# A change to a kernel

A Trainium2 kernel in raw Bass. Each change is traced through the code before it is run; then its result is given, and at the end why.

## The inputs

From the reference program:

~~~python
D_MODEL = 1024
BATCH = 1
SEQ = 256
DEPTH = 2
N_MIXERS = 3
CHUNK = 128
Q_BLOCK = 128
NORM_EPS = 1e-6
MEM_TOKENS = 256
MEM_HEADS = 4
MEM_HEAD_DIM = 128
MEM_WIDTH = MEM_HEADS * MEM_HEAD_DIM
GM_GROUPS = 8
GM_GROUP_DIM = 128
GM_WIDTH = GM_GROUPS * GM_GROUP_DIM
MLA_HEADS = 8
MLA_NOPE = 128
MLA_ROPE = 64
MLA_V = 128
MLA_Q_LORA = 768
MLA_KV_LORA = 256
ROPE_THETA = 10000.0
ML_HEADS = 4
ML_DV = 256
ML_DK = 128
CONV_K = 4
FF_DENSE = 2816
N_EXPERTS = 8
TOP_K = 2
FF_EXPERT = 1792
kernel_name = 'hybrid_gmlp_mla_mlstm_memory_moe_trunk'
~~~

The reference program's inputs, by name, type and shape:

~~~text
x: float32 [1, 256, 1024]
mem: float32 [1, 256, 1024]
positions: int32 [1, 256]
attn_norm: float32 [2, 1024]
mem_norm: float32 [2, 1024]
w_mem_kv: float32 [2, 1024, 1024]
ffn_norm: float32 [2, 1024]
final_norm: float32 [1024]
gm_w_in: float32 [1, 1024, 2560]
gm_v_norm: float32 [1, 1024]
gm_w_s: float32 [1, 8, 128, 128]
gm_b_s: float32 [1, 8, 128]
gm_w_out: float32 [1, 1536, 1024]
mla_w_in: float32 [1, 1024, 1600]
mla_q_norm: float32 [1, 768]
mla_w_uq: float32 [1, 768, 1536]
mla_kv_norm: float32 [1, 256]
mla_w_ukv: float32 [1, 256, 2048]
mla_w_out: float32 [1, 1536, 1024]
ml_w_in: float32 [0, 1024, 3592]
ml_conv_w: float32 [0, 4, 1024]
ml_conv_b: float32 [0, 1024]
ml_gate_b: float32 [0, 8]
ml_h_norm: float32 [0, 1024]
ml_w_out: float32 [0, 1536, 1024]
ff_w_gate: float32 [1, 1024, 2816]
ff_w_up: float32 [1, 1024, 2816]
ff_w_down: float32 [1, 2816, 1024]
moe_w_router: float32 [1, 1024, 8]
moe_b_router: float32 [1, 8]
moe_w_gate: float32 [1, 8, 1024, 1792]
moe_w_up: float32 [1, 8, 1024, 1792]
moe_w_down: float32 [1, 8, 1792, 1024]
~~~

## The kernel

This version passes the check below. Parts that the changes do not touch are left out, as marked.

~~~python
import numpy as np
import concourse.bass as bass
from concourse import mybir
from contextlib import ExitStack
F32 = mybir.dt.float32
F32R = mybir.dt.float32r
I32 = mybir.dt.int32
ALU = mybir.AluOpType
ACT = mybir.ActivationFunctionType
AX = mybir.AxisListType
P = 128
D = 1024
SEQ = 256
NT = SEQ // P
KD = D // P
# ... lines 16 to 27 left out
E = 8
# ... lines 29 to 35 left out
NEG = -1e30
# ... lines 37 to 39 left out
BLOCKS = 2 * E + 2
# ... lines 41 to 44 left out
UNIT = 3584
RAW, SPLIT = 3, 2
# ... lines 47 to 51 left out
        part = float(np.floor(m * 512) / 512 * 2.0 ** int(e))
# ... lines 53 to 55 left out
def build(nc, x, mem, positions, attn_norm, mem_norm, w_mem_kv, ffn_norm, final_norm,
# ... lines 57 to 92 left out
    for h0, n_heads, c0, c1 in ((0, HEADS, NOPE, QK), (0, 4, 0, NOPE), (4, 4, 0, NOPE)):
        units.append((by_head[:, :, h0:h0 + n_heads, c0:c1], QL // P, n_heads * (c1 - c0)))
    U_UQ = [U_QR + 1, U_QR + 2]
    U_UKV = [add(mla_w_ukv[0], 0, KVL // P, c * 1024, 1024) for c in range(2)]
    U_O1 = add_out(mla_w_out[0])
    U_OUT = (U_O0, U_O1)
    U_MOE = len(units)
# ... lines 100 to 104 left out
    def bounds(u):
        k, n = shape_of(u)
        if u < U_FINE:
            return (0, k * n // 2, k * n)
        if u >= U_MOE:
            return tuple(UNIT * i // FINE for i in range(FINE + 1))
        first = [UNIT // 2 * i // (FINE // 2) for i in range(FINE // 2)]
        rest = k * n - UNIT // 2
        return (*first, *(UNIT // 2 + rest * i // (FINE // 2) for i in range(FINE // 2 + 1)))
    def n_pieces(u, it=0):
# ... lines 115 to 117 left out
        for name, count in jobs:
# ... lines 119 to 121 left out
    A_OF = numbered(("q0", 2), ("gv0", 1), ("k0", 2), ("v0", 1), ("gv1", 1), ("gu", 2), ("mix", 2),
# ... lines 123 to 127 left out
    A_V = [A_OF["v0"], A_OF["v1"]]
    A_GV, A_GU = (A_OF["gv0"], A_OF["gv1"]), A_OF["gu"]
    A_MIX = A_OF["mix"]
    A_OUT = [A_OF["out0"], A_OF["out1"]]
    A_FF = [A_OF["ff0"], A_OF["ff1"]]
    A_C = A_OF["c"]
    A_UQ = A_OF["uq"]
    A_UKV = A_OF["ukv"]
    A_RT = A_OF["router"]
    A_MOE = A_OF["experts"]
    T_OF = numbered(("x0", 4), ("mem0", 4), ("ws", 2), ("att0", 8), ("u", 4), ("fn0", 4),
# ... lines 139 to 143 left out
    T_FN = [T_OF["fn0"], T_OF["fn1"]]
    T_FH = [T_OF["fh0"], T_OF["fh1"]]
    T_C, T_ROPE = T_OF["c"], T_OF["rope"]
    T_MOE = T_OF["experts"]
    S_MEM = [0, 4]
    S_LAT = 8
    S_MOE = 14
    slots = nc.dram_tensor("slots", (BLOCKS, P, D), F32, kind="Internal").ap()
    slot_rows = slots.rearrange("b p d -> (b p) d")
    XN_OF = numbered(("x0", 4), ("mem0", 2), ("fn0", 4), ("mem1", 2), ("x1", 4), ("fn1", 4), ("final", NT))
    N_MEM, N_X, N_FN, N_CQ, N_CKV, N_FINAL = (0, 3), (1, 4), (2, 7), 5, 6, 8
# ... lines 155 to 164 left out
        def t_out(self, g):
            return self.t0 + 2 * g + 2 if g < self.n - 1 else self.last_out
    ctx = ExitStack()
    with ctx:
        def sb(name, shape, dt=F32):
            return ctx.enter_context(nc.sbuf_tensor(name, shape, dt))
        def sem(name):
            return ctx.enter_context(nc.semaphore(name))
        raw = sb("raw", [P, RAW * UNIT])
        hi = sb("hi", [P, SPLIT * UNIT], F32R)
        lo = sb("lo", [P, SPLIT * UNIT], F32R)
        xT = [sb(f"xT_{s}", [P, CAT * SEQ], F32R) for s in ("hi", "lo")]
        wk = [sb(f"wk_{s}", [P, 3072], F32R) for s in ("hi", "lo")]
        sel = sb("sel", [P, NT * P], F32R)
# ... lines 179 to 183 left out
        GB1 = sb("GB1", [P, D])
# ... lines 185 to 189 left out
        ones = sb("ones", [P, P])
        tri = sb("tri", [P, P])
        tris = sb("tris", [P, P])
# ... lines 193 to 198 left out
        ssum = sb("ssum", [P, 9, 2])
        rstd = sb("rstd", [P, 9, 2])
# ... lines 201 to 203 left out
        gbs = sb("gbs", [P, NG])
        mx = sb("mx", [P, 14, 4])
        nb = sb("nb", [P, 14, 4])
        den = sb("den", [P, 14, 4])
# ... lines 208 to 214 stand in the diff
        nround = sb("nround", [P, 1], I32)
        slot_of = sb("slot_of", [P, NT, E])
        slot_last = sb("slot_last", [P, NT])
        gate_last = sb("gate_last", [P, NT])
        gate_row = sb("gate_row", [P, 2, NT])
        rowf = sb("rowf", [P, 2, 2, NT])
        row_kept = sb("row_kept", [P, 2, NT], I32)
        row_to = sb("row_to", [P, 2, NT], I32)
        row_from = sb("row_from", [P, 2, NT], I32)
        A = [[ctx.enter_context(nc.psum_tensor(f"A{p}{t}", [P, 512], F32)) for t in range(2)]
             for p in range(2)]
        T = [ctx.enter_context(nc.psum_tensor(f"T{b}", [P, 512], F32)) for b in range(2)]
        S = [ctx.enter_context(nc.psum_tensor(f"S{b}", [P, 512], F32)) for b in range(2)]
# ... lines 228 to 232 left out
        used = sem("used")
        t_done, s_done = sem("t_done"), sem("s_done")
        mixed_done, route_mm, scat_done = sem("mixed_done"), sem("route_mm"), sem("scat_done")
        a_free = [sem(f"a_free{i}") for i in range(2)]
        t_free = [sem(f"t_free{i}") for i in range(2)]
# ... lines 238 to 241 left out
        gb1_in, gb2_in = sem("gb1_in"), sem("gb2_in")
        gbs_in, rope_in, rout_in, mem2_in = sem("gbs_in"), sem("rope_in"), sem("rout_in"), sem("mem2_in")
        consts, ones_set, gain_spread = sem("consts"), sem("ones_set"), sem("gain_spread")
        ssum_done = sem("ssum_done")
        rstd_done = sem("rstd_done")
        pool_step = sem("pool_step")
        xn_done = sem("xn_done")
# ... lines 249 to 252 left out
        rope_ang, rope_cs, rope_done = sem("rope_ang"), sem("rope_cs"), sem("rope_done")
        kr_copied = sem("kr_copied")
        c_ready = sem("c_ready")
# ... lines 256 to 263 stand in the diff
        xs_hi, xs_done = sem("xs_hi"), sem("xs_done")
        act_step = sem("act_step")
        dve_step = sem("dve_step")
        out_done = sem("out_done")
        block = ctx.enter_context(nc.Block())
        xTv = [a[:, :].rearrange("p (k s) -> p k s", s=SEQ) for a in xT]
# ... lines 270 to 272 left out
        xs = [a[:, 0:NT * D].rearrange("p (t d) -> p t d", t=NT) for a in wk]
        ys = [a[:, NT * D:NT * D + D] for a in wk]
        xrow, yrow = R1[:, 0:D], R1[:, D:2 * D]
        xn = R1[:, :].rearrange("p (t d) -> p t d", t=NT)
# ... lines 277 to 281 left out
        xnT = R2[:, :].rearrange("p (k s) -> p k s", k=KD)
# ... lines 283 to 295 left out
        iota = R3[:, 3072:3072 + P]
        sel_end = kr[:, 0].rearrange("p t s -> p (t s)")
        rows_n = R2[:, :].rearrange("p (t d) -> p t d", t=NT)
# ... lines 299 to 302 left out
        junk, junk_v, junk_end = R3[:, 3072:4096], R3[:, 2048:3072], R1[:, D:2 * D]
# ... lines 304 to 309 left out
        def part(ring, u, kk, c0, n):
            at = (u % SPLIT) * UNIT + kk * shape_of(u)[1] + c0
            return ring[:, at:at + n]
# ... lines 313 to 388 left out
        def _(pe):
            def a_job(j):
                if j >= 2:
                    pe.wait_ge(a_free[j % 2], 2 * (j // 2))
                return A[j % 2]
# ... lines 394 to 401 left out
            def split_ready(u, kk, it=0):
                n = shape_of(u)[1]
                columns_ready(u, kk * n, (kk + 1) * n, it)
# ... lines 405 to 410 left out
            def three(out, stat, mov, start, stop):
                nc.tensor.matmul(out, stat[0], mov[1], start=start, stop=False)
                nc.tensor.matmul(out, stat[1], mov[0], start=False, stop=False)
                return nc.tensor.matmul(out, stat[0], mov[0], start=False, stop=stop)
# ... lines 415 to 443 left out
            def transposes(j, blocks):
                bank = t_job(j)
                for i, b in enumerate(blocks):
                    last = nc.tensor.transpose(bank[:, i * P:(i + 1) * P], b, ident[:, :])
                last.then_inc(t_done, 1)
            def transposed(*jobs):
                for j in jobs:
                    pe.wait_ge(t_free[j % 2], 2 * (j // 2 + 1))
            def half_T(src, name, j0, half, parts=2):
                for t in range(NT):
                    pe.wait_ge(xn_done, XN_OF[name] + (2 * half + t + 1 if parts == 2 else t + 1))
                    transposes(j0 + 2 * half + t, [src[:, t, (4 * half + i) * P:(4 * half + i + 1) * P]
                                                   for i in range(4)])
            def attend(a, g, scores):
                if g + 1 < a.n:
                    t, hs, n = a.groups[g + 1]
                    bank = s_job(a.s0 + g + 1)
                    for i, hd in enumerate(hs):
                        last = scores(bank[:, i * n:(i + 1) * n], hd, t, n)
                    last.then_inc(s_done, 1)
                if 0 <= g < a.n:
                    pe.wait_ge(prob_done, a.s0 + g + 1)
                    transposes(a.t_prob(g), [PP[:, g % 2, i * P:(i + 1) * P] for i in range(4)])
                if g >= 1:
                    t, hs, n = a.groups[g - 1]
                    transposed(a.t_prob(g - 1))
                    bank = t_job(a.t_out(g - 1))
                    nk = n // P
                    for i, hd in enumerate(hs):
                        for b in range(nk):
                            at = (i * nk + b) * P
                            last = nc.tensor.matmul(bank[:, i * P:(i + 1) * P],
                                                    a.values[:, b, hd * P:(hd + 1) * P],
                                                    PPT[:, (g - 1) % 2, at:at + P],
                                                    start=b == 0, stop=b == nk - 1)
                    last.then_inc(t_done, 1)
# ... lines 480 to 482 left out
            def lat_scores(out, hd, t, n):
                nc.tensor.matmul(out, qn[:, hd, t * P:(t + 1) * P], kn[:, hd, 0:n],
                                 start=True, stop=False)
                return nc.tensor.matmul(out, qrT[:, hd // 2, t * P:(t + 1) * P],
# ... lines 487 to 495 stand in the diff
                        pair[c] = a_job(A_OUT[layer] + c)
                    project(U_OUT[layer][r][c], pair[c], xTv, OUT_ROWS[r], r == 0, r == 2,
                            inside.get(i))
            def nothing():
# ... lines 500 to 665 left out
            def rows_8():
                attend(att, 0, lat_scores)
                transposed(mem_heads[1].t_out(2), mem_heads[1].t_out(3))
            def rows_0():
                attend(att, 3, lat_scores)
# ... lines 671 to 716 stand in the diff
                for b in range(2):
                    j = tj + b
                    pe.wait_ge(t_free[j % 2], ve * PER_T + 2 * (j // 2))
                    for i in range(4):
# ... lines 721 to 727 stand in the diff
            bank = s_job(S_MOE)
            for t in range(NT):
                last = nc.tensor.transpose(bank[:, t * P:(t + 1) * P], sel_end[:, t * P:(t + 1) * P], ident[:, :])
# ... lines 731 to 807 left out
            scatter(0)
            scatter(1)
        @block.scalar
# ... lines 811 to 817 stand in the diff
                if u in (U_QR, *U_UQ):
# ... lines 819 to 825 stand in the diff
                    act_copy(piece(hi, SPLIT, u, i), piece(raw, RAW, u, i)).then_inc(hi_done, 1)
            def square_sums(n, src, n_cols=D, c0=0, scratch=junk):
                for t in range(NT):
                    if n or t:
                        act.wait_ge(ssum_done, 2 * n + t)
                    nc.scalar.activation(scratch[:, 0:n_cols], src[:, t, c0:c0 + n_cols], ACT.Square,
                                         accum_out=ssum[:, n, t:t + 1]).then_inc(ssum_done, 1)
            def t_bank(j, n=4):
                act.wait_ge(t_done, j + 1)
                return T[j % 2][:, 0:n * P].rearrange("p (k s) -> p k s", k=n)
# ... lines 836 to 871 left out
            def scaled(n, t):
                return rstd[:, n, t:t + 1]
# ... lines 874 to 924 left out
            def residual_in(j0):
                for j in (j0, j0 + 1):
                    act.wait_ge(a_free[j % 2], 2 * (j // 2 + 1))
# ... lines 928 to 1028 left out
            for t in range(NT):
                act_copy(qrT[:, :, t * P:(t + 1) * P], t_bank(T_ROPE + t)
                         ).then_inc(t_free[(T_ROPE + t) % 2], 2)
            j = T_ROPE + 2
            act.wait_ge(t_done, j + 1)
            act_copy(krT[:, :, :].rearrange("p b s -> p (b s)"), T[j % 2][:, :]).then_inc(t_free[j % 2], 2)
            attend(att, 4, mem_scale(1))
            att = lat_heads
            attend(att, -1, lat_scale)
            split(U_UKV[0] + 2)
            keys_values(1)
# ... lines 1040 to 1069 stand in the diff
                    act.wait_ge(t_done, it * PER_T + j + 1)
                    act_copy(xg[0][:, b * 512:(b + 1) * 512], T[j % 2][:, :]).then_inc(t_free[j % 2], 1)
            def output_rows(c, ve):
                act.wait_ge(used, ve * MU + U_MOE)
# ... lines 1074 to 1080 left out
            def silu(c, ve):
# ... lines 1082 to 1085 left out
                for b in range(2):
                    nc.scalar.activation(esilu[:, b * EN:(b + 1) * EN], A[j % 2][b][:, 0:EN], ACT.Silu
                                         ).then_inc(a_free[j % 2], 1)
            def hidden_hi(c, tj, ve):
                for n, blocks in enumerate((4, 3)):
                    j, at = tj + n, (7 * c + 4 * n) * P
                    act.wait_ge(t_done, ve * PER_T + j + 1)
# ... lines 1093 to 1098 stand in the diff
            act.wait_ge(route_done, 1)
            rounds = act.value_load(nround[0:1, 0:1], min_val=E, max_val=2 * E)
            U, t1 = U_MOE, T_MOE + 2
            with act.Fori(0, rounds) as ve:
# ... lines 1103 to 1124 left out
            for t in range(NT):
# ... lines 1126 to 1128 left out
                if t:
                    act.wait_ge(ssum_done, 2 * N_FINAL + 1)
                nc.scalar.activation(junk_end, h[:, t, :], ACT.Square,
                                     accum_out=ssum[:, N_FINAL, t:t + 1]).then_inc(ssum_done, 1)
        @block.vector
        def _(dve):
            steps = [0]
            def step(ins):
# ... lines 1137 to 1144 stand in the diff
                                            ).then_inc(lo_done, 1)
            def normalise(n, src, dst, gain):
                dve.wait_ge(rstd_done, n + 1)
                for t in range(NT):
                    nc.vector.scalar_tensor_tensor(dst[:, t, :], src[:, t, :], rstd[:, n, t:t + 1],
                                                   gain[:, :], ALU.mult, ALU.mult).then_inc(xn_done, 1)
            def times_gain(half, gain):
                cols = slice(half * 512, (half + 1) * 512)
                times_row(half, gain[:, cols])
            def times_row(half, row):
                cols = slice(half * 512, (half + 1) * 512)
# ... lines 1156 to 1209 left out
            def add_residual(j, c0, n, u):
                dve.wait_ge(used, u + 1)
                for t in range(NT):
                    nc.vector.tensor_tensor(h[:, t, c0:c0 + n], A[j % 2][t][:, 0:n], h[:, t, c0:c0 + n],
                                            ALU.add).then_inc(a_free[j % 2], 1)
            def added(j):
                dve.wait_ge(a_free[j % 2], 2 * (j // 2 + 1))
# ... lines 1217 to 1458 left out
            split(U_UKV[1] + 2)
            (a0, a1), (b0, b1), (c0, c1) = U_OUT[1]
            for stages, u in (((1,), a0), ((2, 3), a1), ((4,), b0), ((5, 6), b1)):
# ... lines 1462 to 1518 stand in the diff
                                            ALU.subtract).then_inc(t_free[j % 2], 1)
            def output_lo(c):
                dve.wait_ge(y_hi, c + 1)
                cols = slice(c * 512, (c + 1) * 512)
                nc.vector.tensor_tensor(ys[1][:, cols], S[(S_MOE + c) % 2][:, :], ys[0][:, cols].bitcast(F32),
                                        ALU.subtract).then_inc(s_free[(S_MOE + c) % 2], 1)
# ... lines 1525 to 1527 left out
            def add_outputs(t):
                for c in range(2):
                    s = S_MOE + 2 + 2 * t + c
                    dve.wait_ge(scat_done, 2 * t + c + 1)
                    cols = slice(c * 512, (c + 1) * 512)
                    nc.vector.scalar_tensor_tensor(h[:, t, cols], S[s % 2][:, :], gate_last[:, t:t + 1],
                                                   h[:, t, cols], ALU.mult, ALU.add).then_inc(s_free[s % 2], 1)
            def multiply(c, ve, t_before):
# ... lines 1536 to 1539 left out
                for b in range(2):
                    cols = slice(b * EN, (b + 1) * EN)
                    nc.vector.tensor_tensor(ehid[:, cols], A[ju % 2][b][:, 0:EN], esilu[:, cols],
                                            ALU.mult).then_inc(a_free[ju % 2], 1)
            def hidden_lo(c, tj, ve):
                for n, blocks in enumerate((4, 3)):
                    j, at = tj + n, (7 * c + 4 * n) * P
                    dve.wait_ge(t_free[j % 2], ve * PER_T + 2 * (j // 2) + 1)
# ... lines 1548 to 1583 stand in the diff
                split(U + 2, ve)
                split(U + 3, ve)
                split(U + 4, ve)
# ... lines 1587 to 1616 left out
        def _(pool):
            steps = [0]
            def step(ins):
                steps[0] += 1
                ins.then_inc(pool_step, 1)
                pool.wait_ge(pool_step, steps[0])
            def gain(dst, vector, done, n=D):
                pool.dma_start(dst, vector.partition_broadcast(P)).then_inc(done, 16)
            def inverse_rms(out, sums, n_values, done, cols):
                step(nc.gpsimd.tensor_scalar(out, sums, 1.0 / n_values, EPS, ALU.mult, ALU.add))
                nc.gpsimd.tensor_tensor(out, out, mhalf[:, 0:cols], ALU.pow).then_inc(done, 1)
            def norm(n, n_values=D):
                pool.wait_ge(ssum_done, 2 * n + 2)
                inverse_rms(rstd[:, n, :], ssum[:, n, :], n_values, rstd_done, NT)
# ... lines 1631 to 1634 left out
            step(nc.gpsimd.affine_select(out=ident[:, :], in_=ident[:, :], pattern=[[-1, P]],
                                         compare_op=ALU.not_equal, fill=1.0, base=0, channel_multiplier=1))
            step(nc.gpsimd.affine_select(out=tri[:, :], in_=tri[:, :], pattern=[[1, P]],
                                         compare_op=ALU.is_ge, fill=0.0, base=0, channel_multiplier=-1))
            step(nc.gpsimd.affine_select(out=tris[:, :], in_=tris[:, :], pattern=[[1, P]],
# ... lines 1640 to 1646 stand in the diff
            nc.gpsimd.memset(sel[:, :].bitcast(F32), 0.0).then_inc(zero_set, 1)
            pool.wait_ge(xn_done, XN_OF["mem0"])
            gain(GB2[:, :], ffn_norm[0], gb2_in)
            pool.dma_start(gbs[:, :], gm_b_s[0].rearrange("g t -> t g"),
                           allow_slow_non_contiguous=True).then_inc(gbs_in, 16)
            pool.dma_start(posi[:, :], positions.rearrange("a (t p) -> p (a t)", p=P),
                           allow_slow_non_contiguous=True).then_inc(rope_in, 16)
# ... lines 1654 to 1659 stand in the diff
            inverse_rms(vrs[:, :, :].rearrange("p t g -> p (t g)"), vss[:, :, :].rearrange("p t g -> p (t g)"),
                        P, vrs_done, NT * NG)
            pool.wait_ge(vn_done, NT)
            gain(GB1[:, :], mem_norm[1], gb1_in)
            norm(N_FN[0])
            pool.wait_ge(xn_done, XN_OF["mem1"])
            gain(GB2[:, :], attn_norm[1], gb2_in)
            j = A_FF[1] + 7
            pool.wait_ge(a_free[j % 2], 2 * (j // 2 + 1))
# ... lines 1669 to 1671 left out
            pool.wait_ge(xn_done, XN_OF["x1"])
            gain(GB1[:, 0:QL], mla_q_norm[0], gb1_in)
            gain(GB1[:, QL:D], mla_kv_norm[0], gb1_in)
            norm(N_CQ, QL)
# ... lines 1676 to 1686 stand in the diff
            pool.wait_ge(row_to_set, 1)
            for k in range(2):
# ... lines 1689 to 1695 stand in the diff
            pool.wait_ge(y_stored, rounds * 16 + 16)
            step(nc.gpsimd.tensor_tensor(row_from[:, :, :], row_to[:, :, :], row_kept[:, :, :], ALU.mult))
            for k in range(2):
# ... lines 1699 to 1723 left out
~~~

## The check

Each version is built for the chip and then run in the instruction-level simulator with its race detector on. The run must end, and the outputs must be finite and agree with the reference within bounds. A version can fail by a data race, a semaphore race, a deadlock, NaN or inf, wrong values, a read of memory that it has not written, or a refusal by the build. The simulator fills memory that was never written with NaN and refuses most reads of bytes that still belong to an earlier tile.

## Change 1, to the kernel above

~~~diff
--- before.py
+++ after.py
@@ -208,7 +208,12 @@
         rden = sb("rden", [P, 14, 4])
         wr = sb("wr", [P, KD, E])
         br = sb("br", [P, E])
-        prio = sb("prio", [P, E])
+        lane = sb("lane", [P, E])
+        gcol = sb("gcol", [P, KD])
+        top = sb("top", [P, NT, 8])
+        which = sb("which", [P, NT, 8], mybir.dt.uint32)
+        half_sum = sb("half_sum", [P, NT, 2])
+        ahead = sb("ahead", [P, NT, E])
         rt = sb("rt", [P, 12, NT, E])
         r1 = sb("r1", [P, 10, NT])
         rsm = sb("rsm", [P, NT * 32])
@@ -256,8 +261,10 @@
         rt_exp_in, rt_exp = sem("rt_exp_in"), sem("rt_exp")
         mask_done, route_done = sem("mask_done"), sem("route_done")
         sel_done, sel_turned, selT_set = sem("sel_done"), sem("sel_turned"), sem("selT_set")
-        zero_set, zero_in, row_to_set, row_from_set = (sem("zero_set"), sem("zero_in"), sem("row_to_set"),
-                                                       sem("row_from_set"))
+        zero_set, zero_in, row_to_set = sem("zero_set"), sem("zero_in"), sem("row_to_set")
+        tile_out, half_summed, rstd_0, gcol_in = (sem("tile_out"), sem("half_summed"), sem("rstd_0"),
+                                                  sem("gcol_in"))
+        router_set, ahead_set = sem("router_set"), sem("ahead_set")
         rows_ready, xg_in, xrow_in = sem("rows_ready"), sem("xg_in"), sem("xrow_in")
         y_stored, y_back = sem("y_stored"), sem("y_back")
         y_hi = sem("y_hi")
@@ -487,9 +494,9 @@
                                         krT[:, hd % 2, 0:n], start=False, stop=True)
             def emptied(j):
                 pe.wait_ge(a_free[j % 2], 2 * (j // 2 + 1))
-            def out_projection(layer, stages, inside):
+            def out_projection(layer, stages, inside, count=6):
                 pair = [None, None]
-                for i in range(6):
+                for i in range(count):
                     r, c = i // 2, i % 2
                     stages[i]()
                     if r == 0:
@@ -671,46 +678,72 @@
                 transposed(att.t_out(0), att.t_out(1))
             def rows_4():
                 attend(att, 6, lat_scores)
-                transposed(att.t_out(3), att.t_out(4))
-            out_projection(1, (rows_8, nothing, rows_0, nothing, rows_4, nothing),
+                transposed(att.t_out(3))
+            out_projection(1, (rows_8, nothing, rows_0, nothing),
                            {0: {3: lambda: attend(att, 1, lat_scores)}, 1: {2: stage_2},
                             2: {2: lambda: transposed(att.t_out(2)),
                                 3: lambda: attend(att, 4, lat_scores)},
-                            3: {2: lambda: attend(att, 5, lat_scores)},
-                            4: {2: lambda: transposed(att.t_out(5))},
-                            5: {3: lambda: half_T(xn, "fn1", T_FN[1], 0)}})
-            pair = a_job(A_RT)
-            pe.wait_ge(rout_in, 32)
-            for half in range(2):
+                            3: {2: lambda: attend(att, 5, lat_scores)}}, 4)
+            def turn_h(t, half):
+                j = A_OUT[1] + half
+                pe.wait_ge(a_free[j % 2], 2 * (j // 2) + t + 1)
+                transposes(T_FN[1] + 2 * t + half,
+                           [h[:, t, (4 * half + i) * P:(4 * half + i + 1) * P] for i in range(4)])
+            def logits(t, half):
+                transposed(T_FN[1] + 2 * t + half)
+                if t == 0 and half == 0:
+                    a_job(A_RT)
+                    pe.wait_ge(router_set, 1)
+                for kk in range(4 * half, 4 * half + 4):
+                    last = nc.tensor.matmul(A[A_RT % 2][t][:, 0:E], xnT[:, kk, t * P:(t + 1) * P], wr[:, kk, :],
+                                            start=kk == 0, stop=kk == KD - 1)
                 if half:
-                    half_T(xn, "fn1", T_FN[1], 1)
-                transposed(T_FN[1] + 2 * half, T_FN[1] + 2 * half + 1)
-                for t in range(NT):
-                    for kk in range(4 * half, 4 * half + 4):
-                        last = nc.tensor.matmul(pair[t][:, 0:E], xnT[:, kk, t * P:(t + 1) * P],
-                                                wr[:, kk, :], start=kk == 0, stop=kk == KD - 1)
-            last.then_inc(route_mm, 1)
+                    last.then_inc(route_mm, 1)
+            rows_4()
+            pair = [A[(A_OUT[1] + c) % 2] for c in range(2)]
+            beside = {(1, 0, 0): lambda: (transposed(att.t_out(4)), turn_h(0, 0)),
+                      (1, 0, 2): lambda: (transposed(att.t_out(5)), turn_h(0, 1)),
+                      (1, 1, 2): lambda: turn_h(1, 0),
+                      (1, 1, 3): lambda: (logits(0, 0), logits(0, 1))}
+            for t in range(NT):
+                for c in range(2):
+                    u = U_OUT[1][2][c]
+                    for kk in range(4):
+                        if (t, c, kk) in beside:
+                            beside[t, c, kk]()
+                        if t == 0:
+                            split_ready(u, kk)
+                        last = three(pair[c][t][:, :], [a[:, 4 + kk, t * P:(t + 1) * P] for a in xTv],
+                                     (part(hi, u, kk, 0, 512), part(lo, u, kk, 0, 512)), False, kk == 3)
+                    last.then_inc(used if t else tile_out, 1)
+            logits(1, 0)
+            turn_h(1, 1)
             pair = a_job(A_RT + 1)
+            mask = rt[:, 0]
             pe.wait_ge(mask_done, 1)
-            mask = rt[:, 0]
             nc.tensor.matmul(pair[0][:, 0:E], tris[:, :], mask[:, 0, :], start=True, stop=True)
             nc.tensor.matmul(pair[1][:, 0:E], ones[:, :], mask[:, 0, :], start=True, stop=False)
-            nc.tensor.matmul(pair[1][:, 0:E], tris[:, :], mask[:, 1, :], start=False, stop=True)
             nc.tensor.matmul(pair[0][:, E:2 * E], ones[:, :], mask[:, 0, :], start=True, stop=False)
-            nc.tensor.matmul(pair[0][:, E:2 * E], ones[:, :], mask[:, 1, :], start=False,
-                             stop=True).then_inc(route_mm, 1)
+            logits(1, 1)
+            pe.wait_ge(mask_done, 2)
+            nc.tensor.matmul(pair[1][:, 0:E], tris[:, :], mask[:, 1, :], start=False, stop=True
+                             ).then_inc(route_mm, 1)
+            nc.tensor.matmul(pair[0][:, E:2 * E], ones[:, :], mask[:, 1, :], start=False, stop=True
+                             ).then_inc(route_mm, 1)
             def gather(tj):
                 for b in range(2):
                     bank = t_job(tj + b)
                     for i in range(4):
                         d = 4 * b + i
-                        n = 0
-                        for src in (xs[1], xs[0]):
-                            for t in range(NT):
-                                last = nc.tensor.matmul(bank[:, i * P:(i + 1) * P],
-                                                        src[:, t, d * P:(d + 1) * P],
-                                                        sel[:, t * P:(t + 1) * P], start=n == 0, stop=n == 3)
-                                n += 1
+                        for n, (src, t) in enumerate(((xs[0], 0), (xs[1], 0), (xs[0], 1))):
+                            last = nc.tensor.matmul(bank[:, i * P:(i + 1) * P], src[:, t, d * P:(d + 1) * P],
+                                                    sel[:, t * P:(t + 1) * P], start=n == 0, stop=False)
+                    if b == 0:
+                        pe.wait_ge(xs_done, NT)
+                    for i in range(4):
+                        d = 4 * b + i
+                        last = nc.tensor.matmul(bank[:, i * P:(i + 1) * P], xs[1][:, 1, d * P:(d + 1) * P],
+                                                sel[:, P:2 * P], start=False, stop=True)
                     last.then_inc(t_done, 1)
             def turn_rows(tj, ve):
                 pe.wait_ge(xrow_in, ve * 16 + 16)
@@ -721,7 +754,8 @@
                         last = nc.tensor.transpose(T[j % 2][:, i * P:(i + 1) * P],
                                                    xrow[:, (4 * b + i) * P:(4 * b + i + 1) * P], ident[:, :])
                     last.then_inc(t_done, 1)
-            pe.wait_ge(xs_done, NT)
+            pe.wait_ge(xs_done, 1)
+            pe.wait_ge(xs_hi, NT)
             pe.wait_ge(sel_done, 1)
             gather(T_MOE)
             pe.wait_ge(sel_done, 2)
@@ -811,7 +845,7 @@
         def _(act):
             def act_copy(out, in_):
                 return nc.scalar.activation(out, in_, ACT.Copy)
-            def split(u, it=0):
+            def split(u, it=0, ids=None):
                 n = len(bounds(u)) - 1
                 if u < U_MOE:
                     act.wait_ge(raw_full[u % RAW], 16 * (u // RAW + 1))
@@ -819,7 +853,7 @@
                     act.wait_ge(blocks_in[u % RAW], 16 * (QL // P - 1))
                 if u >= SPLIT:
                     act.wait_ge(used, it * MU + u - SPLIT + 1)
-                for i in range(n):
+                for i in range(n) if ids is None else ids:
                     if u >= U_MOE and i % (n // 2) == 0:
                         act.wait_ge(half_full[u % RAW][i // (n // 2)],
                                     it * (16 * MU // RAW) + 16 * ((u - U_MOE) // RAW + 1))
@@ -1040,30 +1074,46 @@
             attend(att, 0, lat_scale)
             split(U_UKV[1] + 2)
             (a0, a1), (b0, b1), (c0, c1) = U_OUT[1]
-            for stages, u in (((1,), a0), ((2, 3), a1), ((4,), b0), ((5, 6), b1), ((), c0)):
+            for stages, u in (((1,), a0), ((2, 3), a1), ((4,), b0), ((5, 6), b1)):
                 for g in stages:
                     attend(att, g, lat_scale)
                 split(u + 2)
-            def router_in(half):
-                for t in range(NT):
-                    j = T_FN[1] + 2 * half + t
-                    act_copy(xnT[:, 4 * half:4 * half + 4, t * P:(t + 1) * P], t_bank(j)
-                             ).then_inc(t_free[j % 2], 2)
-            router_in(0)
-            residual_in(A_OUT[1])
-            square_sums(N_FN[1], h)
-            router_in(1)
-            act.wait_ge(rstd_done, N_FN[1] + 1)
-            for t in range(NT):
+            def router_in(t, half):
+                j = T_FN[1] + 2 * t + half
+                act_copy(xnT[:, 4 * half:4 * half + 4, t * P:(t + 1) * P], t_bank(j)
+                         ).then_inc(t_free[j % 2], 2)
+            def half_square(t, half):
+                j, n = A_OUT[1] + half, N_FN[1]
+                act.wait_ge(a_free[j % 2], 2 * (j // 2) + t + 1)
+                if half or t:
+                    act.wait_ge(half_summed, t + half)
+                if t:
+                    act.wait_ge(ssum_done, 2 * n + t)
+                done = ssum_done if half else half_summed
+                nc.scalar.activation(junk[:, half * 512:(half + 1) * 512], h[:, t, half * 512:(half + 1) * 512],
+                                     ACT.Square, accum_out=half_sum[:, t, half:half + 1]).then_inc(done, 1)
+            def rows_hi(t):
+                act.wait_ge(xn_done, XN_OF["fn1"] + 2 * t + 2)
+                if t:
+                    act.wait_ge(rstd_done, N_FN[1] + 1)
+                else:
+                    act.wait_ge(rstd_0, 1)
                 nc.scalar.activation(xs[0][:, t, :], xn[:, t, :], ACT.Copy, scale=scaled(N_FN[1], t)
                                      ).then_inc(xs_hi, 1)
-            act.wait_ge(route_mm, 1)
-            for t in range(NT):
-                nc.scalar.activation(rows_n[:, t, :], xn[:, t, :], ACT.Copy, scale=scaled(N_FN[1], t)
-                                     ).then_inc(rows_ready, 1)
+            router_in(0, 0)
+            half_square(0, 0)
+            router_in(0, 1)
+            half_square(0, 1)
+            rows_hi(0)
+            half_square(1, 0)
+            router_in(1, 0)
+            split(U_MOE, 0, (0,))
+            half_square(1, 1)
+            router_in(1, 1)
+            rows_hi(1)
+            split(U_MOE, 0, (1, 2, 3))
             act.wait_ge(rt_exp_in, 1)
             nc.scalar.activation(r1[:, 3, :], r1[:, 2, :], ACT.Exp).then_inc(rt_exp, 1)
-            split(c1 + 2)
             def gathered_hi(tj, it):
                 for b in range(2):
                     j = tj + b
@@ -1093,6 +1143,11 @@
                     act_copy(hT[0][:, at:at + blocks * P], T[j % 2][:, 0:blocks * P]
                              ).then_inc(t_free[j % 2], 1)
             gathered_hi(T_MOE, 0)
+            split(U_MOE + 1)
+            act.wait_ge(route_mm, NT)
+            for t in range(NT):
+                nc.scalar.activation(rows_n[:, t, :], xn[:, t, :], ACT.Copy, scale=scaled(N_FN[1], t)
+                                     ).then_inc(rows_ready, 1)
             act.wait_ge(rows_ready, NT)
             act.wait_ge(sel_turned, 1)
             act_copy(selT[:, :], S[S_MOE % 2][:, 0:NT * P]).then_inc(selT_set, 1)
@@ -1137,8 +1192,8 @@
                 steps[0] += 1
                 ins.then_inc(dve_step, 1)
                 dve.wait_ge(dve_step, steps[0])
-            def split(u, it=0):
-                for i in range(len(bounds(u)) - 1):
+            def split(u, it=0, ids=None):
+                for i in range(len(bounds(u)) - 1) if ids is None else ids:
                     dve.wait_ge(hi_done, n_pieces(u, it) + i + 1)
                     nc.vector.tensor_tensor(piece(lo, SPLIT, u, i), piece(raw, RAW, u, i),
                                             piece(hi, SPLIT, u, i).bitcast(F32), ALU.subtract
@@ -1462,57 +1517,71 @@
                 for g in stages:
                     lat_stage(g)
                 split(u + 2)
-            dve.wait_ge(gb1_in, 80)
-            add_residual(A_OUT[1], 0, 512, c0)
-            added(A_OUT[1])
-            times_gain(0, GB1)
-            split(c0 + 2)
-            add_residual(A_OUT[1] + 1, 512, 512, c1)
-            added(A_OUT[1] + 1)
-            times_gain(1, GB1)
-            def bc(a):
-                return a.unsqueeze(2).to_broadcast([P, NT, E])
-            mask, lg, eq, oh1, oh2, g = (rt[:, i] for i in range(6))
-            j = A_RT
-            dve.wait_ge(rstd_done, N_FN[1] + 1)
-            dve.wait_ge(rout_in, 32)
-            dve.wait_ge(route_mm, 1)
-            for t in range(NT):
-                last = nc.vector.scalar_tensor_tensor(lg[:, t, :], A[j % 2][t][:, 0:E],
-                                                      rstd[:, N_FN[1], t:t + 1], br[:, :], ALU.mult, ALU.add)
-            last.then_inc(a_free[j % 2], 2)
-            dve.wait_ge(a_free[j % 2], 2 * (j // 2 + 1))
-            pr = prio[:, :].unsqueeze(1).to_broadcast([P, NT, E])
-            for i, oh in enumerate((oh1, oh2)):
-                step(nc.vector.tensor_reduce(r1[:, i, :], lg, AX.X, ALU.max))
-                step(nc.vector.tensor_tensor(eq, lg, bc(r1[:, i, :]), ALU.is_equal))
-                step(nc.vector.tensor_tensor(eq, eq, pr, ALU.mult))
-                step(nc.vector.tensor_reduce(r1[:, 9, :], eq, AX.X, ALU.max))
-                step(nc.vector.tensor_tensor(oh, eq, bc(r1[:, 9, :]), ALU.is_equal))
-                if i == 0:
-                    step(nc.vector.scalar_tensor_tensor(lg, oh, NEG, lg, ALU.mult, ALU.add))
-            nc.vector.tensor_tensor(r1[:, 2, :], r1[:, 1, :], r1[:, 0, :], ALU.subtract).then_inc(rt_exp_in, 1)
-            nc.vector.tensor_tensor(mask, oh1, oh2, ALU.add).then_inc(mask_done, 1)
-            for t in range(NT):
+            def add_tile(t, c):
+                j = A_OUT[1] + c
+                if t:
+                    dve.wait_ge(used, U_OUT[1][2][c] + 1)
+                else:
+                    dve.wait_ge(tile_out, c + 1)
+                cols = slice(c * 512, (c + 1) * 512)
+                nc.vector.tensor_tensor(h[:, t, cols], A[j % 2][t][:, :], h[:, t, cols], ALU.add
+                                        ).then_inc(a_free[j % 2], 1)
+            def gain_tile(t, c):
+                j = A_OUT[1] + c
+                dve.wait_ge(a_free[j % 2], 2 * (j // 2) + t + 1)
+                cols = slice(c * 512, (c + 1) * 512)
+                nc.vector.tensor_tensor(xn[:, t, cols], h[:, t, cols], GB1[:, cols], ALU.mult).then_inc(xn_done, 1)
+            def rows_lo(t):
                 dve.wait_ge(xs_hi, t + 1)
                 nc.vector.scalar_tensor_tensor(xs[1][:, t, :], xn[:, t, :], rstd[:, N_FN[1], t:t + 1],
                                                xs[0][:, t, :].bitcast(F32), ALU.mult, ALU.subtract
                                                ).then_inc(xs_done, 1)
+            mask, lg, oh1, oh2 = (rt[:, i] for i in (0, 1, 3, 4))
+            def choose(t):
+                j = A_RT
+                if t:
+                    dve.wait_ge(rstd_done, N_FN[1] + 1)
+                else:
+                    dve.wait_ge(rstd_0, 1)
+                dve.wait_ge(route_mm, t + 1)
+                nc.vector.scalar_tensor_tensor(lg[:, t, :], A[j % 2][t][:, 0:E], rstd[:, N_FN[1], t:t + 1],
+                                               br[:, :], ALU.mult, ALU.add).then_inc(a_free[j % 2], 1)
+                dve.wait_ge(a_free[j % 2], 2 * (j // 2) + t + 1)
+                step(nc.vector.max(top[:, t, :], lg[:, t, :]))
+                step(nc.vector.max_index(which[:, t, :], top[:, t, :], lg[:, t, :]))
+                step(nc.vector.tensor_tensor(rt[:, 3:5, t, :], lane[:, :].unsqueeze(1).to_broadcast([P, 2, E]),
+                                             which[:, t, 0:2].unsqueeze(2).to_broadcast([P, 2, E]), ALU.is_equal))
+                nc.vector.tensor_tensor(mask[:, t, :], oh1[:, t, :], oh2[:, t, :], ALU.add).then_inc(mask_done, 1)
+            add_tile(0, 0)
+            add_tile(0, 1)
+            dve.wait_ge(gb1_in, 80)
+            gain_tile(0, 0)
+            gain_tile(0, 1)
+            add_tile(1, 0)
+            gain_tile(1, 0)
+            rows_lo(0)
+            add_tile(1, 1)
+            dve.wait_ge(rout_in, 32)
+            choose(0)
+            gain_tile(1, 1)
+            choose(1)
+            dve.wait_ge(mask_done, NT)
+            dve.wait_ge(consts, 2)
             j = A_RT + 1
-            dve.wait_ge(route_mm, 2)
+            dve.wait_ge(route_mm, NT + 1)
             for t in range(NT):
-                step(nc.vector.scalar_tensor_tensor(slot_of[:, t, :], A[j % 2][t][:, 0:E], 1e4,
-                                                    mask[:, t, :], ALU.add, ALU.mult))
-            nc.vector.tensor_reduce(r1[:, 7, 0:1], A[j % 2][0][:, E:2 * E], AX.X, ALU.max
-                                    ).then_inc(a_free[j % 2], 2)
-            dve.wait_ge(a_free[j % 2], 2 * (j // 2 + 1))
-            step(nc.vector.tensor_scalar(slot_of[:, :, :], slot_of[:, :, :], -1e4, None, ALU.add))
-            def one_hot(dst, slots):
-                for t in range(NT):
-                    last = nc.vector.tensor_scalar(dst[:, t * P:(t + 1) * P], iota, slots(t), None, ALU.is_equal)
-                last.then_inc(sel_done, 1)
-            def gathered_lo(tj, it):
-                for b in range(2):
+                last = nc.vector.tensor_scalar(sel[:, t * P:(t + 1) * P], iota, A[j % 2][t][:, 0:1],
+                                               mask[:, t, 0:1], ALU.is_equal, ALU.mult)
+            last.then_inc(sel_done, 1)
+            dve.wait_ge(route_mm, NT + 2)
+            for t in range(NT):
+                nc.vector.tensor_copy(ahead[:, t, :], A[j % 2][t][:, 0:E])
+            nc.vector.tensor_reduce(r1[:, 7, 0:1], A[j % 2][0][:, E:2 * E], AX.X, ALU.max).then_inc(ahead_set, 1)
+            dve.wait_ge(ahead_set, 1)
+            nc.vector.tensor_tensor(r1[:, 2, :], top[:, :, 1], top[:, :, 0], ALU.subtract).then_inc(rt_exp_in, 1)
+            rows_lo(1)
+            def gathered_lo(tj, it, banks=(0, 1)):
+                for b in banks:
                     j, cols = tj + b, slice(b * 512, (b + 1) * 512)
                     dve.wait_ge(t_free[j % 2], it * PER_T + 2 * (j // 2) + 1)
                     nc.vector.tensor_tensor(xg[1][:, cols], T[j % 2][:, :], xg[0][:, cols].bitcast(F32),
@@ -1548,36 +1617,22 @@
                     nc.vector.tensor_tensor(hT[1][:, at:at + blocks * P], T[j % 2][:, 0:blocks * P],
                                             hT[0][:, at:at + blocks * P].bitcast(F32), ALU.subtract
                                             ).then_inc(t_free[j % 2], 1)
-            dve.wait_ge(consts, 2)
-            one_hot(sel, lambda t: slot_of[:, t, 0:1])
-            step(nc.vector.tensor_scalar(r1[:, 7, 1:2], r1[:, 7, 0:1], P + 0.5, float(E), ALU.is_gt, ALU.mult))
-            nc.vector.tensor_scalar(nround[:, :], r1[:, 7, 1:2], float(E), None, ALU.add).then_inc(route_done, 1)
-            step(nc.vector.tensor_scalar(r1[:, 8, 0:1], r1[:, 7, 1:2], -float(P) / E, None, ALU.mult))
-            step(nc.vector.tensor_scalar(slot_last[:, :], slot_of[:, :, E - 1], r1[:, 8, 0:1], None, ALU.add))
-            dve.wait_ge(t_done, T_ROPE + 3)
-            one_hot(sel_end, lambda t: slot_last[:, t:t + 1])
+            split(U_MOE, 0, (0,))
+            gathered_lo(T_MOE, 0, (0,))
+            split(U_MOE, 0, (1, 2))
+            gathered_lo(T_MOE, 0, (1,))
+            split(U_MOE, 0, (3,))
+            split(U_MOE + 1)
             dve.wait_ge(rt_exp, 1)
             step(nc.vector.tensor_scalar(r1[:, 4, :], r1[:, 3, :], 1.0, None, ALU.add))
             step(nc.vector.reciprocal(r1[:, 5, :], r1[:, 4, :]))
             step(nc.vector.tensor_tensor(r1[:, 6, :], r1[:, 3, :], r1[:, 5, :], ALU.mult))
-            gathered_lo(T_MOE, 0)
-            split(c1 + 2)
-            rowv, rowk = rt[:, 6], rt[:, 7:9]
-            step(nc.vector.tensor_scalar(rowv, slot_of[:, :, :], P - 0.5, float(P * (E - 1)), ALU.is_gt, ALU.mult))
-            step(nc.vector.tensor_tensor(rowv, rowv, slot_of[:, :, :], ALU.add))
-            step(nc.vector.scalar_tensor_tensor(rowv, pr, -float(P), rowv, ALU.mult, ALU.add))
-            for k, oh in enumerate((oh1, oh2)):
-                step(nc.vector.tensor_tensor(rowk[:, k], oh, rowv, ALU.mult))
-                step(nc.vector.tensor_reduce(rowf[:, 0, k], rowk[:, k], AX.X, ALU.add))
-            nc.vector.tensor_scalar(row_to[:, :, :], rowf[:, 0], float(P * (E + 1)), None, ALU.add
-                                    ).then_inc(row_to_set, 1)
-            step(nc.vector.tensor_scalar(r1[:, 8, 1:2], r1[:, 7, 1:2], float(P), -float(P), ALU.mult, ALU.add))
-            step(nc.vector.tensor_scalar(rowf[:, 1], rowf[:, 0], r1[:, 8, 1:2], None, ALU.is_lt))
-            nc.vector.tensor_copy(row_kept[:, :, :], rowf[:, 1]).then_inc(row_from_set, 1)
+            dve.wait_ge(row_to_set, 1)
             step(nc.vector.tensor_tensor(gate_row[:, :, :], rowf[:, 1], r1[:, 5:7, :], ALU.mult))
             step(nc.vector.tensor_tensor(r1[:, 0, :], oh1[:, :, E - 1], r1[:, 5, :], ALU.mult))
             step(nc.vector.tensor_tensor(r1[:, 1, :], oh2[:, :, E - 1], r1[:, 6, :], ALU.mult))
             step(nc.vector.tensor_tensor(gate_last[:, :], r1[:, 0, :], r1[:, 1, :], ALU.add))
+            dve.wait_ge(route_done, 1)
             rounds = dve.value_load(nround[0:1, 0:1], min_val=E, max_val=2 * E)
             U, t1 = U_MOE, T_MOE + 2
             with dve.Fori(0, rounds) as ve:
@@ -1640,7 +1695,7 @@
                                          compare_op=ALU.is_gt, fill=0.0, base=0, channel_multiplier=-1))
             step(nc.gpsimd.affine_select(out=cmask[:, :], in_=cmask[:, :], pattern=[[-1, P]],
                                          compare_op=ALU.is_ge, fill=NEG, base=0, channel_multiplier=1))
-            nc.gpsimd.iota(prio[:, :], pattern=[[-1, E]], base=E, channel_multiplier=0,
+            nc.gpsimd.iota(lane[:, :], pattern=[[1, E]], base=0, channel_multiplier=0,
                            allow_small_or_imprecise_dtypes=True).then_inc(consts, 1)
             norm(N_MEM[0])
             norm(N_X[0])
@@ -1654,6 +1709,8 @@
             pool.dma_start(freq[:, :], rope_freq.partition_broadcast(P)).then_inc(rope_in, 16)
             pool.dma_start(wr[:, :, :], moe_w_router[0].rearrange("(k p) e -> p k e", p=P)).then_inc(rout_in, 16)
             pool.dma_start(br[:, :], moe_b_router[0].partition_broadcast(P)).then_inc(rout_in, 16)
+            pool.dma_start(gcol[:, :], ffn_norm[1].rearrange("(k p) -> p k", p=P),
+                           allow_slow_non_contiguous=True).then_inc(gcol_in, 16)
             pool.wait_ge(xn_done, XN_OF["fn0"])
             gain(GB1[:, :], gm_v_norm[0], gb1_in)
             pool.wait_ge(vss_done, 1)
@@ -1676,11 +1733,48 @@
             norm(N_CKV, KVL)
             pool.wait_ge(t_done, T_ROPE + 2)
             gain(GB1[:, :], ffn_norm[1], gb1_in)
+            pool.wait_ge(gcol_in, 16)
+            pool.wait_ge(rout_in, 32)
+            nc.gpsimd.tensor_tensor(wr[:, :, :], wr[:, :, :], gcol[:, :].unsqueeze(2).to_broadcast([P, KD, E]),
+                                    ALU.mult).then_inc(router_set, 1)
             pool.wait_ge(t_done, T_FN[1])
             gain(GB2[:, :], final_norm, gb2_in)
-            norm(N_FN[1])
+            n = N_FN[1]
+            for t in range(NT):
+                pool.wait_ge(half_summed, t + 1)
+                pool.wait_ge(ssum_done, 2 * n + t + 1)
+                step(nc.gpsimd.tensor_tensor(ssum[:, n, t:t + 1], half_sum[:, t, 0:1], half_sum[:, t, 1:2], ALU.add))
+                inverse_rms(rstd[:, n, t:t + 1], ssum[:, n, t:t + 1], D, rstd_done if t else rstd_0, 1)
             nc.gpsimd.iota(iota, pattern=[[1, P]], base=0, channel_multiplier=0,
                            allow_small_or_imprecise_dtypes=True).then_inc(consts, 1)
+            mask, oh = rt[:, 0], rt[:, 3:5]
+            pool.wait_ge(mask_done, NT)
+            pool.wait_ge(ahead_set, 1)
+            step(nc.gpsimd.tensor_scalar(r1[:, 7, 1:2], r1[:, 7, 0:1], P + 0.5, float(E), ALU.is_gt, ALU.mult))
+            nc.gpsimd.tensor_scalar(nround[:, :], r1[:, 7, 1:2], float(E), None, ALU.add).then_inc(route_done, 1)
+            step(nc.gpsimd.tensor_scalar(slot_of[:, :, :], ahead[:, :, :], 1e4, None, ALU.add))
+            step(nc.gpsimd.tensor_tensor(slot_of[:, :, :], slot_of[:, :, :], mask, ALU.mult))
+            step(nc.gpsimd.tensor_scalar(slot_of[:, :, :], slot_of[:, :, :], -1e4, None, ALU.add))
+            step(nc.gpsimd.tensor_scalar(r1[:, 8, 0:1], r1[:, 7, 1:2], -float(P) / E, None, ALU.mult))
+            step(nc.gpsimd.tensor_scalar(slot_last[:, :], slot_of[:, :, E - 1], r1[:, 8, 0:1], None, ALU.add))
+            pool.wait_ge(t_done, T_ROPE + 3)
+            for t in range(NT):
+                last = nc.gpsimd.tensor_scalar(sel_end[:, t * P:(t + 1) * P], iota, slot_last[:, t:t + 1], None,
+                                               ALU.is_equal)
+            last.then_inc(sel_done, 1)
+            rowv, rowk = rt[:, 6], rt[:, 7:9]
+            step(nc.gpsimd.tensor_scalar(rowv, slot_of[:, :, :], P - 0.5, float(P * (E - 1)), ALU.is_gt, ALU.mult))
+            step(nc.gpsimd.tensor_tensor(rowv, rowv, slot_of[:, :, :], ALU.add))
+            step(nc.gpsimd.tensor_scalar(rt[:, 5, 0, :], lane[:, :], float(P), None, ALU.mult))
+            step(nc.gpsimd.tensor_tensor(rowv, rowv, rt[:, 5, 0, :].unsqueeze(1).to_broadcast([P, NT, E]), ALU.add))
+            step(nc.gpsimd.tensor_tensor(rowk, oh, rowv.unsqueeze(1).to_broadcast([P, 2, NT, E]), ALU.mult))
+            for n in (4, 2):
+                step(nc.gpsimd.tensor_tensor(rowk[:, :, :, 0:n], rowk[:, :, :, 0:n], rowk[:, :, :, n:2 * n], ALU.add))
+            step(nc.gpsimd.tensor_tensor(rowf[:, 0], rowk[:, :, :, 0], rowk[:, :, :, 1], ALU.add))
+            step(nc.gpsimd.tensor_scalar(row_to[:, :, :], rowf[:, 0], float(P), None, ALU.add))
+            step(nc.gpsimd.tensor_scalar(r1[:, 8, 1:2], r1[:, 7, 1:2], float(P), float(P * (E - 1)), ALU.mult, ALU.add))
+            step(nc.gpsimd.tensor_scalar(row_kept[:, :, :], rowf[:, 0], r1[:, 8, 1:2], None, ALU.is_lt))
+            nc.gpsimd.tensor_scalar(rowf[:, 1], rowf[:, 0], r1[:, 8, 1:2], None, ALU.is_lt).then_inc(row_to_set, 1)
             pool.wait_ge(zero_in, 16 * (BLOCKS - 1))
             pool.wait_ge(y_stored, 16)
             pool.wait_ge(rows_ready, NT)
@@ -1689,7 +1783,6 @@
                 for t in range(NT):
                     pool.indirect_dma_start(slot_rows, bass.IndirectOffsetOnAxis(row_to[:, k, t:t + 1], 0),
                                             rows_n[:, t, :], None).then_inc(xg_in, 16)
-            pool.wait_ge(row_from_set, 1)
             pool.wait_ge(route_done, 1)
             rounds = pool.value_load(nround[0:1, 0:1], min_val=E, max_val=2 * E)
             pool.wait_ge(xg_in, 16 * 2 * NT)
~~~

### Trace

1. The hunks in order.
- Buffers: `prio` becomes `lane`; `gcol`, `top`, `which`, `half_sum` and `ahead` are new.
- Semaphores: `row_from_set` goes; `tile_out`, `half_summed`, `rstd_0`, `gcol_in`, `router_set` and `ahead_set` come.
- PE: `out_projection` gets `count=4`. The last row group runs tile by tile, with `turn_h` and `logits` beside it. Mask matmuls in the banks of `A_RT + 1` are reordered. `gather` postpones each block's fourth matmul.
- ACT: `split` takes `ids`; half squares, `rows_hi` per tile, `rows_n` later.
- DVE: `add_tile`, `gain_tile`, `choose` with max and max_index, `sel` straight from PSUM, `ahead` copies; row arithmetic leaves.
- Pool: `lane`, `gcol`, scaling of `wr`, per-tile rstd, `slot_of`, `sel_end`, row numbers.

2. Does the tile-wise projection read head outputs before they land? The old waits place groups 0, 1, 2 before rows 0 to 3 and 3, 4, 5 before rows 4 to 7. Tile 0 of the last four rows needs group 3, awaited in `rows_4`. Tile 1 waits for group 4 at (1,0,0) and group 5 at (1,0,2), before kk 2. The `used` increments still come as c0 then c1, both from t=1. The order closes this.

3. Does `turn_h` read `h` too early? `turn_h(0,0)` waits `a_free` at base+1, given by `add_tile(0,0)` after `tile_out` 1. `turn_h(1,0)` waits base+2, given by `add_tile(1,0)` after `used` c0+1. That comes from (1,0), issued before (1,1,2). No cycle. T jobs run +0, +1, +2, +3 on PE, and ACT empties them as (0,0), (0,1), (1,0), (1,1).

4. Half sums: (0,0) raises `half_summed` to 1 and (1,0) to 2; (0,1) raises `ssum_done` to 15 and (1,1) to 16, with n=7. Pool's t=1 trip waits 2 and 16, so all four squares have ended before `iota` is written over the `junk` columns at R3 3072. Each `half_sum` column is written before Pool reads it.

5. Router weights: `gcol` is loaded under `gcol_in` 16, `wr` and `br` under `rout_in` 32. Pool multiplies `wr` and raises `router_set`, which PE awaits before the first logit. Layout (k p) matches in both. `choose(t)` waits for `rstd_0` or `rstd_done`, and for `route_mm` t+1. `which` is uint32 against fp32 `lane`; the Trainium skill says VectorE converts integer operands, exact below 2^24.

6. Can Pool's `sel_done` increment satisfy PE's wait for 1? Pool starts after `ahead_set`, which DVE raises with a reduce queued after the `sel` one-hots. The skill's PSUM page gives DVE a strict order, so the DVE increment is first. Pool's chained operations each pass `step`. The waits for `row_to_set` and `route_done` precede the readers. This closes.

7. Releases of A banks. Rule from `a_job`: `pe.wait_ge(a_free[j % 2], 2 * (j // 2))`, so each job must contribute two increments on its parity.
- `A_OUT[1]` and `A_OUT[1] + 1`: two each through `add_tile`, t=0 and t=1.
- `A_RT`: `choose(0)` and `choose(1)` give one each. Total 2.
- `A_RT + 1`: before the change, the reduce over `A[j % 2][0][:, E:2 * E]` ended in `.then_inc(a_free[j % 2], 2)`. The new reduce ends in `.then_inc(ahead_set, 1)`. The `sel` one-hots raise `sel_done`, the `ahead` copies raise nothing, and Pool raises `route_done`, `sel_done` and `row_to_set`. Does another added line supply the two? The added increments of `a_free` are only in `add_tile` and `choose`, with j at `A_OUT[1] + c` and `A_RT`. None supplies them.

8. Consequence with numbers. Let j = `A_RT + 1` and q = j//2. Before it `a_free[j % 2]` stands at 2q, which lets `a_job(A_RT + 1)` pass. After the router it should be 2q+2 and stays 2q. The next expert job on that parity, j+2, needs 2((j+2)//2) = 2q+2. Its missing counts could come only from its own readers, `silu` or `multiply`, which follow its matmuls. PE stops there, ACT or DVE waits for its product, and the others wait behind them. The expert waits themselves are in left-out lines, unchanged by the diff; they were counted for a kernel in which `A_RT + 1` gave two, and the count is monotone. `A_RT` was numbered as a job and followed by `experts`, so a shortfall of two is fatal to an exact count.

9. `gather` on one bank: for i=0 to 3 the first matmul has `start=n == 0`, then two more follow, and only afterwards does a second loop add `xs[1][:, 1]` with `start=False`. The skill's PSUM page says a first_mm matmul clears the written-bits of the whole 2 KiB bank over the written quadrants. The starts of blocks 1, 2 and 3 clear block 0's bits. The late matmul on blocks 0 to 2 then finds clear bits and overwrites the three-term sum with a low part. Block 3 alone keeps its sum. On a chip the first expert's inputs for six of eight 128-row blocks would be almost zero: finite and wrong. The wait on `xs_done` orders the data but does not restore bits.

10. The same question for the mask banks: `pair[0][:, 0:E]` is complete before `pair[0][:, E:2 * E]` starts, and that group's second matmul follows with no other start in the bank. `pair[1]` holds one group. Logits use one bank per tile. These hold.

11. `split(U_MOE, 0, (0,))` then `(1, 2, 3)` on ACT matches DVE's 0, (1, 2), 3 in `hi_done` order, if the left-out FINE is 4. `rows_n` waits `route_mm` 2, after the last read of `xnT`, so its write over R2 is ordered.

12. Ranking: two faults stand. The gather overwrite corrupts numbers. The missing release of `A_RT + 1` stops PE at the first or second expert projection on every schedule, before any output is complete. The forecast is a hang; wrong values rank second, should the expert waits prove looser than the printed rule.

Verdict before the run: it deadlocks (chance of passing: 4 in 100).

### Result

The version failed with a data race.

~~~text
PsumBankConflict: PSUM bank conflict (core 0): DVE READ(A10) and the earlier PE WRITE(A10) both use PSUM bank 2, partitions 0-31, and nothing orders them: the earlier instruction is PE instruction #2771 and engine DVE is only synchronized with PE instructions through #2770.
Prior Instruction I-3809 :  PE Matmult out=[dt.float32@A10_set+8:[[512, 128], [1, 8]]] in=[dt.float32@rt_set+8:[[192, 128], [1, 8]], dt.float32@ones_set:[[128, 128], [1, 128]]] start_tensor_calc=False stop_tensor_calc=True tile_size=(128, 128) tile_position=(0, 0)  update:S[route_mm]++1
Current Instruction I-6056 : DVE TensorScalarPtr wait:S[route_mm]>=3 out=[dt.float32r@sel_set:[[256, 128], [1, 128]]] in=[dt.float32@R3_set+3072:[[4096, 128], [1, 128]], dt.float32@A10_set:[[512, 128], [1, 1]], dt.float32@rt_set:[[192, 128], [1, 1]]] op0=AluOpType.is_equal reverse0=False op1=AluOpType.mult reverse1=False apply_transpose=False is_tensor_scalar_addr=False is_scalar_tensor_tensor=False is_tensor_tensor_scan=False negate_second_output=False 
~~~

## Why change 1 failed

Another version passed the same check. Against the failing version:

~~~diff
--- before.py
+++ after.py
@@ -718,32 +718,28 @@
                     last.then_inc(used if t else tile_out, 1)
             logits(1, 0)
             turn_h(1, 1)
-            pair = a_job(A_RT + 1)
+            pair, total = a_job(A_RT + 1), A[A_RT % 2][0][:, E:2 * E]
             mask = rt[:, 0]
             pe.wait_ge(mask_done, 1)
             nc.tensor.matmul(pair[0][:, 0:E], tris[:, :], mask[:, 0, :], start=True, stop=True)
             nc.tensor.matmul(pair[1][:, 0:E], ones[:, :], mask[:, 0, :], start=True, stop=False)
-            nc.tensor.matmul(pair[0][:, E:2 * E], ones[:, :], mask[:, 0, :], start=True, stop=False)
+            nc.tensor.matmul(total, ones[:, :], mask[:, 0, :], start=True, stop=False)
             logits(1, 1)
             pe.wait_ge(mask_done, 2)
             nc.tensor.matmul(pair[1][:, 0:E], tris[:, :], mask[:, 1, :], start=False, stop=True
                              ).then_inc(route_mm, 1)
-            nc.tensor.matmul(pair[0][:, E:2 * E], ones[:, :], mask[:, 1, :], start=False, stop=True
+            nc.tensor.matmul(total, ones[:, :], mask[:, 1, :], start=False, stop=True
                              ).then_inc(route_mm, 1)
             def gather(tj):
                 for b in range(2):
                     bank = t_job(tj + b)
                     for i in range(4):
                         d = 4 * b + i
-                        for n, (src, t) in enumerate(((xs[0], 0), (xs[1], 0), (xs[0], 1))):
+                        for n, (src, t) in enumerate(((xs[0], 0), (xs[1], 0), (xs[0], 1), (xs[1], 1))):
+                            if b == 0 and i == 0 and n == 3:
+                                pe.wait_ge(xs_done, NT)
                             last = nc.tensor.matmul(bank[:, i * P:(i + 1) * P], src[:, t, d * P:(d + 1) * P],
-                                                    sel[:, t * P:(t + 1) * P], start=n == 0, stop=False)
-                    if b == 0:
-                        pe.wait_ge(xs_done, NT)
-                    for i in range(4):
-                        d = 4 * b + i
-                        last = nc.tensor.matmul(bank[:, i * P:(i + 1) * P], xs[1][:, 1, d * P:(d + 1) * P],
-                                                sel[:, P:2 * P], start=False, stop=True)
+                                                    sel[:, t * P:(t + 1) * P], start=n == 0, stop=n == 3)
                     last.then_inc(t_done, 1)
             def turn_rows(tj, ve):
                 pe.wait_ge(xrow_in, ve * 16 + 16)
@@ -1575,8 +1571,8 @@
             last.then_inc(sel_done, 1)
             dve.wait_ge(route_mm, NT + 2)
             for t in range(NT):
-                nc.vector.tensor_copy(ahead[:, t, :], A[j % 2][t][:, 0:E])
-            nc.vector.tensor_reduce(r1[:, 7, 0:1], A[j % 2][0][:, E:2 * E], AX.X, ALU.max).then_inc(ahead_set, 1)
+                nc.vector.tensor_copy(ahead[:, t, :], A[j % 2][t][:, 0:E]).then_inc(a_free[j % 2], 1)
+            nc.vector.tensor_reduce(r1[:, 7, 0:1], A[A_RT % 2][0][:, E:2 * E], AX.X, ALU.max).then_inc(ahead_set, 1)
             dve.wait_ge(ahead_set, 1)
             nc.vector.tensor_tensor(r1[:, 2, :], top[:, :, 1], top[:, :, 0], ALU.subtract).then_inc(rt_exp_in, 1)
             rows_lo(1)
~~~

After the change, PE ends the router with two matmuls, each raising `route_mm`. The logits give 1 and 2, `pair[1][:, 0:E]` gives 3, and `pair[0][:, E:2 * E]` gives 4. DVE waits for `NT + 1`, which is 3, and its one-hot for t=0 reads `A[j % 2][0][:, 0:1]`. That operand is A10, the bank the fourth matmul still writes. The columns differ (0 against 8 to 15), but the bank is the same. The message names this pair: the PE write is #2771 and DVE is ordered only through #2770. The deciding rule is in both the message and the skill's PSUM page: order by bank and quadrant, not by address.

The old code waited `route_mm` 2, raised by the last matmul into either bank, before any such read.

In the repair, `total` moves to `A[A_RT % 2][0]`, and the reduce reads it there after count 4. A10 then has no PE write after count 3. `choose(0)` has read the new bank before `mask_done` reaches 1, so this cures the race. The later reuse of that bank waits behind `xs_done` `NT`, given by `rows_lo(1)` after `ahead_set`.

A chip would be harmed if the accesses overlap: the page reports `PSUM_COLLISION`, wrong reads and no arbitration.

The trace in hindsight. No step tested DVE's new early wait against PE's two increments. Step 10 looked at these banks but asked only about accumulation groups ("These hold"), and step 7 looked only at releases. Setting `dve.wait_ge(route_mm, NT + 1)` beside the two `.then_inc(route_mm, 1)` lines shows that a matmul into `pair[0]` is still outstanding when `A[j % 2][0]` is read.

Step 8's count of the missing `a_free` increments holds on the printed rule, and step 9's overwrite follows from the skill's zero-region rule. Neither was reached in this run, so both are not run. The passing version has neither: the two `ahead` copies raise `a_free`, and `gather` finishes each block before the next start.

Step 12 is false where it counts only two faults and forecasts a hang. It put the hang first as striking on every schedule, but that point lies later, at the expert projections, whose waits are in left-out lines. The race sits before it in the router, and its own wait leaves it unordered whatever the timing.

To carry over. When one wait is split into an earlier and a later count on the same semaphore, list every PSUM write issued after the earlier count and compare banks, not columns, with what the early reader touches.
